# A change to a kernel

A Trainium2 kernel in Tile for eight cores. Each change is traced through the code before it is run; then its result is given, and at the end why.

## The inputs

From the reference program:

~~~python
D_MODEL = 1024
BATCH = 1
SEQ = 256
DEPTH = 2
GRID_W = 64
CTX_LEN = 256
EPS = 1e-6
ROPE_THETA = 10000.0
Q_BLOCK = 128
N_MOD = 6
CHUNK = 128
A_GROUPS = 4
A_WIDTH = 512
A_HEAD = A_WIDTH // A_GROUPS
B_WIDTH = 512
POOL_WINDOWS = (2, 4, 8, 16)
B_GROUP = B_WIDTH // len(POOL_WINDOWS)
AB_IN = 2 * A_WIDTH + B_WIDTH
AB_OUT = A_WIDTH + B_WIDTH
HEAD_DIM = 64
C_HEADS = 8
C_KV_HEADS = 2
C_Q = C_HEADS * HEAD_DIM
C_KV = C_KV_HEADS * HEAD_DIM
D_HEADS = 8
D_NOPE = 64
D_ROPE = 32
D_V = 64
Q_RANK = 384
KV_RANK = 256
OFF_KC = C_Q
OFF_VC = OFF_KC + C_KV
OFF_CQ = OFF_VC + C_KV
OFF_CKV = OFF_CQ + Q_RANK
OFF_KR = OFF_CKV + KV_RANK
CD_IN = OFF_KR + D_ROPE
CD_OUT = C_HEADS * HEAD_DIM + D_HEADS * D_V
D_FF = 2816
N_EXPERTS = 8
TOP_K = 2
D_FF_EXPERT = 2816
kernel_name = "hybrid_diffusion_prefix_trunk"
_drawn_inputs = setup_float32
def setup_float32(seed: int = 0) -> dict:
    key = jax.random.key(0)
    ks = iter(jax.random.split(key, 32))
    n_even = (DEPTH + 1) // 2
    n_odd = DEPTH // 2
    D = D_MODEL
    def nrm(shape, scale):
        return scale * jax.random.normal(next(ks), shape, jnp.float32)
    def gain(shape):
        return 1.0 + 0.1 * jax.random.normal(next(ks), shape, jnp.float32)
    return {
        "x": nrm((BATCH, SEQ, D), 1.0),
        "c": nrm((BATCH, D), 1.0),
        "ctx": nrm((BATCH, CTX_LEN, D), 1.0),
        "c_ctx": nrm((D,), 1.0),
        "ada_w": nrm((DEPTH, D, N_MOD * D), D ** -0.5),
        "ada_b": nrm((DEPTH, N_MOD * D), 0.02),
        "ab_w_in": nrm((n_even, D, AB_IN), D ** -0.5),
        "a_v_gain": gain((n_even, A_WIDTH)),
        "a_w_s": nrm((n_even, A_GROUPS, CHUNK, CHUNK), CHUNK ** -0.5),
        "a_b_s": gain((n_even, A_GROUPS, CHUNK)),
        "b_w_pool": nrm((n_even, len(POOL_WINDOWS), B_GROUP, B_GROUP), B_GROUP ** -0.5),
        "b_scale": gain((n_even, B_WIDTH)),
        "ab_w_out": nrm((n_even, AB_OUT, D), AB_OUT ** -0.5),
        "ffn_w_gate": nrm((n_even, D, D_FF), D ** -0.5),
        "ffn_w_up": nrm((n_even, D, D_FF), D ** -0.5),
        "ffn_w_down": nrm((n_even, D_FF, D), D_FF ** -0.5),
        "cd_w_in": nrm((n_odd, D, CD_IN), D ** -0.5),
        "c_q_gain": gain((n_odd, HEAD_DIM)),
        "c_k_gain": gain((n_odd, HEAD_DIM)),
        "d_cq_gain": gain((n_odd, Q_RANK)),
        "d_ckv_gain": gain((n_odd, KV_RANK)),
        "d_w_uq": nrm((n_odd, Q_RANK, D_HEADS * (D_NOPE + D_ROPE)), Q_RANK ** -0.5),
        "d_w_ukv": nrm((n_odd, KV_RANK, D_HEADS * (D_NOPE + D_V)), KV_RANK ** -0.5),
        "cd_w_out": nrm((n_odd, CD_OUT, D), CD_OUT ** -0.5),
        "moe_router": nrm((n_odd, D, N_EXPERTS), D ** -0.5),
        "moe_w_gate": nrm((n_odd, N_EXPERTS, D, D_FF_EXPERT), D ** -0.5),
        "moe_w_up": nrm((n_odd, N_EXPERTS, D, D_FF_EXPERT), D ** -0.5),
        "moe_w_down": nrm((n_odd, N_EXPERTS, D_FF_EXPERT, D), D_FF_EXPERT ** -0.5),
        "final_gain": gain((D,)),
    }
def setup_float32(seed=0):
    import zlib
    import numpy as np
    out = dict(_drawn_inputs(seed))
    spreads = {}
    factors = {'c_q_gain': 8.0, 'c_k_gain': 7.016, 'd_cq_gain': 3.794}
    for name, (base, spread) in spreads.items():
        noise = np.random.default_rng([zlib.crc32(name.encode()), seed]).standard_normal(out[name].shape)
        drawn = base * np.exp(spread * noise) if base else spread * noise
        out[name] = __import__('jax').numpy.asarray(drawn.astype(out[name].dtype))
    for name, factor in factors.items():
        out[name] = (out[name] * factor).astype(out[name].dtype)
    return out
def setup_inputs():
    return {k: jnp.asarray(v).astype(jnp.bfloat16) for k, v in setup_float32(0).items()}
~~~

## The kernel

This version passes the check below. Parts that the changes do not touch are left out, as marked.

~~~python
import numpy as np
import concourse.bass as bass
from concourse import mybir
BF = mybir.dt.bfloat16
F32 = mybir.dt.float32
H = mybir.dt.float16
I32 = mybir.dt.int32
ACT = mybir.ActivationFunctionType
OP = mybir.AluOpType
AX = mybir.AxisListType
G = [list(range(8))]
A8 = ("core_a", "core_b", "hbm")
EPS = 1e-6
NE = 8
FS = 352
MT = [(0, 128), (128, 128), (256, 96)]
MX = [0, 128, 224]
def input_shard_spec():
    return {
        "ada_w": (None, None, A8),
        "ada_b": (None, A8),
        "a_w_s": (None, None, ("core_b", "hbm"), None),
# ... lines 23 to 45 left out
def _rope(rot):
    ax = rot // 2
    t = np.arange(256)
    inv = 10000.0 ** (-np.arange(0, ax, 2, dtype=np.float32) / ax)
    ang = np.concatenate([(t // 64)[:, None] * inv, (t % 64)[:, None] * inv], -1).astype(np.float32)
    return np.cos(ang), np.sin(ang)
# ... lines 52 to 64 left out
def kernel(tc, ins, outs):
    nc = tc.nc
    V, S, T, P = nc.vector, nc.scalar, nc.tensor, nc.gpsimd
# ... lines 68 to 72 left out
    def sbpool(name, **kw):
        p = tc.sbuf_pool(name=name, bufs=1, **kw)
        es.append(p)
        return p.__enter__()
    wp = sbpool("wts")
    pers = sbpool("pers")
    cur = [pers]
    def phase(name):
        if cur[0] is not pers:
            es.pop().__exit__(None, None, None)
        cur[0] = sbpool(name, reuse_waits="tile") if name else pers
    psp = tc.psum_pool(name="ps", bufs=8)
    pp = psp.__enter__()
    def bank(dt=F32):
        return pp.tile([128, 512 if dt == F32 else 1024], dt, name="bank", tag="bank")
    PERS = set("idh zero iota1 iotaf eps dum xc s16a s16b vrow rtb gqk rtr ident triu onesD ones1 ct cth sil silf vec mine0 mine1 mt0 mt1 mods0 mods1 "
               "sc1_0 sc2_0 sc1_1 sc2_1 xT tmp sq hN rb h2 h1 rtf hb hm lg top nv0 ex".split())
    nrs = [0]
    def table(f, src=None):
        S.activation(dum[:], eps[0:1, 0:1] if src is None else src, f, bias=eps[0:1, 0:1], scale=0.0)
    def rsq(dst, src, after=None):
        nrs[0] += 1
        t = at(list(dst.shape), F32, f"rsq{nrs[0]}")
        i = S.activation(t[:], src, ACT.Sqrt, bias=eps[0:dst.shape[0], 0:1])
        if after is not None:
            tc.add_manual_dep(i.ins, after.ins.name, NOSYNC, reason="table order")
        V.reciprocal(dst, t[:])
    def wt(shape, off, name):
        return wp.tile(shape, BF, name=name, tag=name, offset=off)
    def at(shape, dt, name, **kw):
        return (pers if name in PERS else cur[0]).tile(shape, dt, name=name, tag=name, **kw)
    phase("ph_ab")
# ... lines 105 to 109 left out
    dum = at([1, 1], F32, "dum")
    bulk = []
    NOSYNC = mybir.DependencyInfo(mybir.DependencyClass.NoSync, mybir.DependencyReason.DATA)
    SYNC = mybir.DependencyInfo(mybir.DependencyClass.Sync, mybir.DependencyReason.DATA)
    gate = [None]
    def ldw(out, in_):
        i = ld(out=out, in_=in_)
        if gate[0] is not None:
            tc.add_manual_dep(i.ins, gate[0].ins.name, SYNC, reason="bulk load behind the exchange")
        if len(bulk) >= 2:
            tc.add_manual_dep(i.ins, bulk[-2].ins.name, SYNC, reason="bulk load depth")
        bulk.append(i)
    xd, cd_ = ins["x"], ins["ctx"]
    vrow = at([64, 128], BF, "vrow")
    la = nc.scalar.dma_start
    GU = 11328
    DN = 6144
    w_ada0 = wt([128, 8, 768], 40960, "w_ada0")
    w_in = [wt([128, 8, 512], 8192 * i, f"w_in{i}") for i in range(3)]
    w_out = wt([128, 8, 1024], 24576, "w_out")
    w_fg = wt([128, 8, FS], 5 * GU, "w_fg")
    w_fu = wt([128, 8, FS], 5 * GU + 5632, "w_fu")
    w_fd = wt([128, 3, 1024], 6 * GU, "w_fd")
    w_ada1 = wt([128, 8, 768], 6 * GU + DN, "w_ada1")
# ... lines 134 to 136 left out
    w_ukv = wt([128, 2, 1024], 8 * GU + 44032, "w_ukv")
    def kp(src):
        return src.rearrange("(k p) n -> p k n", p=128)
    ada = ins["ada_w"]
# ... lines 141 to 145 left out
    def rows(p):
        return (nc.s_assert_within(32 * p - 8 + 8 * ((7 - p) // 7), 0, 216), nc.s_assert_within(32 * p, 0, 224),
                nc.s_assert_within(32 * p + 32 - 8 * (p // 7), 0, 248), nc.s_assert_within(128 * (p // 4), 0, 128))
    def vload(a, b, src, q=nc.scalar.dma_start):
        q(out=vrow[a:b, :], in_=src.rearrange("(k p) -> k p", p=128))
    ld(out=cm32[:], in_=c_mat[:])
# ... lines 152 to 157 left out
    for v, (q, src, p, tt) in enumerate(((ld, xd, pid, tx), (la, cd_, apid, tcx))):
# ... lines 159 to 167 left out
    vload(51, 53, ins["d_ckv_gain"][0, :])
    table(ACT.Tanh, None)
    win = ins["ab_w_in"]
    def ld_in(i):
        for h in range(2):
            ldw(out=w_in[i][:, 4 * h:4 * h + 4, :], in_=kp(win[0, 512 * h:512 * h + 512, 512 * i:512 * i + 512]))
    w_gu = [wt([128, 16 * FS], e * GU, f"w_gu{e}") for e in range(NE)]
    w_dn = [wt([128, 3, 1024], 8 * GU + e * DN, f"w_dn{e}") for e in range(NE)]
    def ld_down(dst, src):
        ldw(out=dst[:, 0:2, :], in_=src[0:256, :].rearrange("(m p) n -> p m n", p=128))
        ldw(out=dst[0:96, 2, :], in_=src[256:352, :])
    def ld_gu(es_):
        for e in es_:
            for a, nm in enumerate(("moe_w_gate", "moe_w_up")):
                ldw(out=w_gu[e][:, 8 * FS * a:8 * FS * a + 8 * FS].rearrange("p (k n) -> p k n", k=8), in_=kp(ins[nm][0, e]))
    ld_in(1)
    ws = at([32, 4, 128], BF, "ws")
    la(out=ws[:], in_=ins["a_w_s"][0].rearrange("g p q -> p g q"))
    bsb = at([128, 4, 32], BF, "bsb")
    la(out=bsb[:], in_=ins["a_b_s"][0:1].flatten().partition_broadcast(128).rearrange("a (g p) -> a g p", g=4))
    wpl = at([128, 4, 128], BF, "wpl")
    la(out=wpl[:], in_=ins["b_w_pool"][0].rearrange("g i o -> i g o"))
    ptf = at([96, 4, 64], F32, "ptf")
    ld(out=ptf[:], in_=c_pool[bass.ds(pid, 1), :, :, :].rearrange("a p g t -> (a p) g t"))
    ident = at([128, 128], BF, "ident")
    V.tensor_copy(ident[:], cm32[:, 0:128])
    idh = at([128, 128], H, "idh")
# ... lines 195 to 199 left out
    zero = at([128, 128], BF, "zero")
    V.memset(zero[:], 0.0)
    ones1 = at([128, 128], BF, "ones1")
    V.memset(ones1[:], 1.0)
    iota1 = at([128, 256], BF, "iota1")
    P.iota(iota1[:], [[1, 256]], base=1, channel_multiplier=0, allow_small_or_imprecise_dtypes=True)
    iotaf = at([128, 512], H, "iotaf")
# ... lines 207 to 225 left out
    vgain, bscale, fgain = vec[:, 32:36], vec[:, 36:40], vec[:, 40:48]
    def warm(n, after, bk_=None):
        ps = bank() if bk_ is None else bk_
        for i in range(n):
            m_ = T.matmul(ps[:], zero[:], iotaf[:], start=True, stop=True)
            tc.add_manual_dep(m_.ins, after.ins.name, SYNC, reason="clock keep-alive")
    def ada_mods(l, w):
# ... lines 233 to 246 left out
        M = every[:].rearrange("p r (i v) -> p (r i) v", v=2)
# ... lines 248 to 252 left out
    def xchg(out, in_, **kw):
        with tc.collective(replica_groups=G, shared_outs=[out], sems=1) as cc:
            (recv,) = cc.sems
            inc = cc.remote_dma_broadcast_einops(out, in_, remote_sem=recv, **kw)
            gate[0] = cc.last_trigger
            cc.wait_inc(recv, inc, acquire=[out])
    def xchg2(outs_, ins_, **kw):
        with tc.collective(replica_groups=G, shared_outs=[o[:] for o in outs_], sems=2) as cc:
            incs = [cc.remote_dma_broadcast_einops(o[:], i, remote_sem=r, **kw) for o, i, r in zip(outs_, ins_, cc.sems)]
            gate[0] = cc.last_trigger
            for o, r, n in zip(outs_, cc.sems, incs):
                cc.wait_inc(r, n, acquire=[o[:]])
    def gather(out, in_, pat, **kw):
        xchg(out, in_, repeat=pat, **kw)
    def a2a(out, in_, pat="R p S f -> S p R f"):
        xchg(out, in_, rearrange=pat)
# ... lines 269 to 280 left out
    tiles = [(tx, 128), (tcx, 128), (th, 96)]
# ... lines 282 to 286 left out
    pst = bank(BF)
# ... lines 288 to 310 left out
        pst = bank(H)
# ... lines 312 to 315 left out
    table(ACT.Gelu, rst[0:1, 0:1])
    def mod1(k, v, h_, src, eng):
        sc, sh = m0["sc1"][:, k, v:v + 1], m0["sh1"][:, k, v:v + 1]
        if eng:
            S.activation(h_[:, k, v, :], src, ACT.Identity, bias=sh, scale=sc)
        else:
            V.tensor_scalar(h_[:, k, v, :], src, sc, sh, OP.mult, OP.add)
# ... lines 323 to 379 left out
    def vb(a):
        return a.unsqueeze(3).to_broadcast([128, 8, 2, 32])
    def v4(a):
        return a.rearrange("p k (v t) -> p k v t", v=2)
    last = [None]
# ... lines 385 to 387 left out
    rb = at([128, 64], F32, "rb")
    def resid(pss_, g, n=64, sc=None, st=None):
        st = bank() if st is None else st
        for h in (0, 4):
            q = slice(h, h + 4)
            pv = pss_[h // 4][:, 0:4 * n].rearrange("p (k t) -> p k t", k=4)
            if n == 64:
                o, a = [z.rearrange("p k (v t) -> p k v t", v=2) for z in (tmp[:, q, :], pv)]
                V.tensor_mul(o, a, g[:, q, :].unsqueeze(3).to_broadcast([128, 4, 2, 32]))
            else:
                V.tensor_mul(tmp[:, q, 0:32], pv, g[:, q, 0:1].to_broadcast([128, 4, 32]))
            last[0] = V.tensor_add(xT[:, q, 0:n], xT[:, q, 0:n], tmp[:, q, 0:n])
            S.activation(sq[:, q, 0:n], xT[:, q, 0:n], ACT.Square)
            for k in range(h, h + 4):
                T.matmul(st[:, 0:n], onesD[:], sq[:, k, 0:n], start=(k == 0), stop=(k == 7))
        if n == 64:
            V.tensor_mul(v4(xc[:]), v4(xT[:]), vb(sc[:]))
        else:
            V.tensor_mul(xc[:, :, 0:32], xT[:, :, 0:32], sc[:, :, 0:1].to_broadcast([128, 8, 32]))
        rsq(rb[:, 0:n], st[:, 0:n])
        V.tensor_mul(hN[:, :, 0:n], xc[:, :, 0:n], rb[:, 0:n].unsqueeze(1).to_broadcast([128, 8, n]))
    def shift(out, sh, n=64):
        if n == 64:
            last[0] = V.tensor_add(v4(out[:]), v4(hN[:]), vb(sh))
        else:
            V.tensor_add(hN[:, :, 0:n], hN[:, :, 0:n], sh[:, :, 0:1].to_broadcast([128, 8, 32]))
# ... lines 414 to 433 left out
    for i, nm in enumerate(("c_q_gain", "c_k_gain")):
# ... lines 435 to 438 left out
    rtr = at([128, 8, 8], BF, "rtr")
# ... lines 440 to 451 left out
    m1 = ada_mods(1, w_ada1)
# ... lines 453 to 455 left out
    for hf in range(2):
# ... lines 457 to 471 left out
    for hf in range(2):
        ps = bank()
        for r in range(8):
            T.matmul(ps[:, 0:256], idh[:], fr[hf][:, r, :], start=(r == 0), stop=(r == 7))
        psf.append(ps)
    phase("ph_l1")
    tabs = at([64, 2, 10, 64], H, "tabs")
    for h0, hn, gi in ((0, 8, 0), (8, 2, 2)):
        for z in range(2):
            P.tensor_mul(tabs[:, z, h0:h0 + hn, :], rtb[:, 64 * z:64 * z + 64].unsqueeze(1).to_broadcast([64, hn, 64]),
                         gqk[:, gi + z, :].unsqueeze(1).to_broadcast([64, hn, 64]))
    h1 = at([128, 8, 64], H, "h1")
    resid(psf, m0["g2"], 64, m1["sc1"])
    shift(h1, m1["sh1"])
    zp = []
    for a, b in ((1152, 1440), (768, 1152), (512, 768), (0, 512)):
        ps = bank()
        for k in range(8):
# ... lines 490 to 493 left out
    st1 = at([64, 12], F32, "st1")
    junk = at([64, 384], BF, "junk1")
    sqz = at([64, 10, 64], F32, "sqz")
    krs = at([64, 32], F32, "krs")
# ... lines 498 to 503 left out
    S.copy(out=krs[:], in_=zA[:, 256:288])
    S.activation(sqz[:, 8:10, :], zC[:, 0:128].rearrange("p (h d) -> p h d", d=64), ACT.Square, scale=0.125)
    S.activation(sqz[:, 0:8, :], zD.rearrange("p (h d) -> p h d", d=64), ACT.Square, scale=0.125)
    pst = bank(H)
# ... lines 508 to 526 left out
    S.copy(out=pk[:, :, 128:192].rearrange("p (a b) d -> p a b d", a=2),
           in_=zC[:, 128:256].rearrange("p (a d) -> p a d", a=2).unsqueeze(2).to_broadcast([64, 2, 4, 64]))
# ... lines 529 to 544 left out
    def rt(a, b):
        return rtb[:, a:b].unsqueeze(1).to_broadcast([64, 4, b - a])
    for a in range(2):
# ... lines 548 to 550 left out
        V.tensor_mul(qr[:, q4, 1, :], qd[a][:, :, 64:96], rt(128, 160))
        S.copy(out=pk[:, q4, 192:256], in_=qd[a][:, :, 0:64])
        S.copy(out=pk[:, q4, 384:448], in_=kvp[a][:, :, 64:128])
        pi = V.tensor_copy(pk[:, q4, 288:352], kvp[a][:, :, 0:64])
    V.tensor_add(pk[:, :, 256:288], qr[:, :, 0, :], qr[:, :, 1, :])
    rk = at([64, 8, 448], H, "rk")
    table(ACT.Exp, st1[0:1, 0:1])
    a2a(rk[:], pk[:])
    warm(8, pi)
    ld_gu(range(2, 5))
    v2 = at([128, 4, 128], H, "v2")
    for i, vo in enumerate((128, 384)):
        for b in range(2):
            P.tensor_copy(v2[64 * b:64 * b + 64, :, 64 * i:64 * i + 64], rk[:].rearrange("p (c b) f -> p c b f", b=2)[:, :, b, vo:vo + 64])
    pq = bank(H)
    for r in range(8):
        T.transpose(pq[:, 64 * r:64 * r + 64], rk[:, r, 0:128], idh[0:64, 0:64])
    qT = [at([64, 256], H, "qT0"), at([96, 256], H, "qT1")]
    kT = [at([64, 512], H, "kT0"), at([96, 512], H, "kT1")]
    V.tensor_copy(qT[0][:].rearrange("p (r t) -> p r t", r=8), pq[0:64, 0:512].rearrange("p (r t) -> p r t", r=8)[:, :, 0:32])
    S.copy(out=kT[0][:], in_=pq[64:128, 0:512])
# ... lines 572 to 576 left out
    S.copy(out=kT[1][:], in_=pk_[0:96, 0:512])
# ... lines 578 to 594 left out
    for c in range(4):
# ... lines 596 to 601 left out
        if b:
            S.copy(out=prT[c][:].rearrange("p r q -> p (r q)"), in_=pt_[:, 0:512])
        else:
            V.tensor_copy(prT[c][:].rearrange("p r q -> p (r q)"), pt_[:, 0:512])
        for r in range(4):
            T.matmul(pso[64 * i:64 * i + 64, 128 * b:128 * b + 128], v2[:, r, 64 * i:64 * i + 64], prT[c][:, r, :], start=(r == 0), stop=(r == 3), skip_group_check=True)
        if b:
            V.tensor_copy(oT[64 * i:64 * i + 64].rearrange("p r t -> p (r t)"), pso[64 * i:64 * i + 64, 0:256])
    ro = at([128, 8, 32], H, "ro")
    table(ACT.Sqrt, pr[3][0:1, 0:1])
    a2a(ro[:], oT[:])
    ld_gu(range(5, 7))
    pm2 = [bank(), bank()]
    for j in range(8):
        for r in range(8):
            T.matmul(pm2[j // 4][:, 32 * (j % 4):32 * (j % 4) + 32], w_co[:, r, 128 * j:128 * j + 128], ro[:, r, :], start=(r == 0), stop=(r == 7), skip_group_check=True)
    resid(pm2, m1["g1"], 32, m1["sc2"])
    table(ACT.Exp, rb[0:1, 0:1])
    shift(None, m1["sh2"], 32)
    rtf = at([128, 8, 8], F32, "rtf")
    V.tensor_copy(rtf[:], rtr[:])
    psl = bank()
    for k in range(8):
        T.matmul(psl[0:32, 0:8], hN[:, k, 0:32], rtf[:, k, :], start=(k == 0), stop=(k == 7))
    hb = at([128, 8, 32], H, "hb")
    S.copy(out=hb[:], in_=hN[:, :, 0:32])
    pst = bank(H)
    for k in range(8):
        T.transpose(pst[0:32, 128 * k:128 * k + 128], hb[:, k, :], idh[:])
    hm = at([32, 1032], H, "hm")
    S.copy(out=hm[:, 0:512], in_=pst[0:32, 0:512])
    V.tensor_copy(hm[:, 512:1024], pst[0:32, 512:1024])
    lg = at([32, 8], F32, "lg")
    V.tensor_copy(lg[:], psl[0:32, 0:8])
    top = at([32, 8], F32, "top")
    V.max(top[:], lg[:])
    nv0 = at([32, 2], F32, "nv0")
    V.tensor_scalar_mul(nv0[:, 0:1], top[:, 0:1], -1.0)
    ex = at([32, 8], F32, "ex")
    S.activation(ex[:], lg[:], ACT.Exp, bias=nv0[:, 0:1])
    V.tensor_scalar(lg[:], lg[:], top[:, 1:2], None, OP.is_ge)
    V.tensor_mul(lg[:], lg[:], ex[:])
    V.tensor_reduce(nv0[:, 1:2], lg[:], AX.X, OP.add)
    V.reciprocal(nv0[:, 1:2], nv0[:, 1:2])
    V.tensor_scalar_mul(hm[:, 1024:1032], lg[:], nv0[:, 1:2])
    phase("ph_moe")
    hall = at([128, 2, 1032], H, "hall")
    gather(hall[:], hm[:], "R (p b) f -> S (R p) b f", sizes={"b": 2})
    ld_gu(range(7, 8))
    for e in range(NE):
        src = ins["moe_w_down"][0, e]
        ldw(out=w_dn[e][:, 0:2, :], in_=src[0:256, :].rearrange("(m p) n -> p m n", p=128))
        ldw(out=w_dn[e][:, 2, :], in_=src[224:352, :])
    psp.__exit__(None, None, None)
    with tc.psum_pool(name="mps", bufs=1) as mp:
        bk = [mp.tile([128, 512], F32, name=f"bk{i}", tag=f"bk{i}") for i in range(8)]
        def half(i):
            return bk[i][:].rearrange("p (a n) -> p a n", a=2)
        for i in range(8):
            T.matmul(bk[i][:], zero[:], iotaf[:], start=True, stop=True)
        gt = at([128, 2, 8], F32, "gt")
        V.tensor_copy(gt[:], hall[:, :, 1024:1032])
        mk = at([128, 2, 8], BF, "mk")
        V.tensor_scalar(mk[:], gt[:], 0.0, None, OP.is_gt)
        mkf = at([128, 2, 8], F32, "mkf")
        V.tensor_copy(mkf[:], mk[:])
        rkp = bk[7][:, 0:24].rearrange("p (a e) -> p a e", a=3)
        T.matmul(rkp[:, 0, :], triu[:], mk[:, 0, :], start=True, stop=True, skip_group_check=True)
        T.matmul(rkp[:, 1, :], ones1[:], mk[:, 0, :], start=True, stop=False, skip_group_check=True)
        T.matmul(rkp[:, 1, :], triu[:], mk[:, 1, :], start=False, stop=True, skip_group_check=True)
        T.matmul(rkp[:, 2, :], ones1[:], mk[:, 0, :], start=True, stop=False, skip_group_check=True)
        T.matmul(rkp[:, 2, :], ones1[:], mk[:, 1, :], start=False, stop=True, skip_group_check=True)
        r1 = at([128, 2, 8], F32, "r1")
        V.scalar_tensor_tensor(r1[:], rkp[:, 0:2, :], 1.0, mkf[:], OP.add, OP.mult)
        cnt = at([128, 8], F32, "cnt")
        V.tensor_copy(cnt[:], rkp[:, 2, :])
        cum = at([128, 9], F32, "cum")
        V.memset(cum[:, 0:1], 0.0)
        one8 = at([128, 8], F32, "one8")
        V.memset(one8[:], 1.0)
        V.tensor_tensor_scan(cum[:, 1:9], one8[:], cnt[:], 0.0, OP.mult, OP.add)
        ri = at([1, 16], I32, "ri")
        V.tensor_scalar(ri[:, 0:8], cnt[0:1, :], 1.0, 256.0, OP.max, OP.min)
        V.tensor_scalar_min(ri[:, 8:16], cum[0:1, 0:8], 512.0)
        smt = at([128, 4, 256], H, "smt")
        yc = [at([128, 2, 768], H, f"yc{i}") for i in range(4)]
        sub = tc.sbuf_pool(name="sub1", bufs=1, reuse_waits="tile")
        cur[0] = sub.__enter__()
        pe_t = [at([128, 2, 256], BF, f"pe{e}") for e in range(4)]
        def onehot(e):
            V.tensor_scalar(pe_t[e % 4][:, 0, :], iota1[:], r1[:, 0, e:e + 1], None, OP.is_equal)
            P.tensor_scalar(pe_t[e % 4][:, 1, :], iota1[:], r1[:, 1, e:e + 1], None, OP.is_equal)
        onehot(0)
        onehot(1)
        why = "the counts are clamped to 1..256 and the starts to 0..512 just before the load"
        def vals(eng, a, b, hi):
            return nc.values_load_multi_w_load_instructions(ri[0:1, a:b], engines=[eng], min_val=1 if a == 0 else 0, max_val=hi,
                                                            skip_runtime_bounds_check_because=why)[1]
        ET = mybir.EngineType
        regs = {}
        for nm, eng, et in (("pe", T, ET.PE), ("act", S, ET.Activation), ("dve", V, ET.DVE)):
            ns = vals(et, 0, 8, 256)
            for h in (0, 4):
                pat = [[(1, v)] if nm == "pe" else [(1, v), (256, 2)] for v in ns[h:h + 4]]
                for z in range(0, 4, 4 if nm == "pe" else 2):
                    w = 4 if nm == "pe" else 2
                    eng.move_shape([eng.shape_register(h + z + q) for q in range(w)], pat[z:z + w])
            regs[nm] = [eng.shape_register(q) for q in range(8)]
        ost = vals(ET.DVE, 8, 16, 512) + vals(ET.Activation, 8, 16, 512)
        hg = [at([128, 8, 256], BF, f"hg{i}") for i in range(2)]
        fa = at([128, NE, 3, 256], BF, "fa")
        def do_gather(e):
            for j in range(4):
                pb = half(j % 2)
                for a in range(2):
                    k = 2 * j + a
                    for b in range(2):
                        T.matmul(pb[:, a, :].shape_from_register(regs["pe"][e]), hall[:, b, 128 * k:128 * k + 128],
                                 pe_t[e % 4][:, b, :].shape_from_register(regs["pe"][e]), start=(b == 0), stop=(b == 1), skip_group_check=True)
                dst = hg[e % 2][:, 2 * j:2 * j + 2, :]
                if j != 2:
                    S.activation(dst.shape_from_register(regs["act"][e]), pb.shape_from_register(regs["act"][e]), ACT.Copy)
                else:
                    V.tensor_scalar(dst.shape_from_register(regs["dve"][e]), pb.shape_from_register(regs["dve"][e]), 1.0, None, OP.mult)
        sgm = [at([128, 256], F32, f"sgm{i}") for i in range(2)]
        def do_gu(e):
            for m, o in enumerate(MX):
                pb = half(4 + m)
                for a in range(2):
                    for k in range(8):
                        T.matmul(pb[:, a, :].shape_from_register(regs["pe"][e]), w_gu[e][:, (8 * a + k) * FS + o:(8 * a + k) * FS + o + 128],
                                 hg[e % 2][:, k, :].shape_from_register(regs["pe"][e]), start=(k == 0), stop=(k == 7), skip_group_check=True)
                s_ = sgm[m % 2]
                S.activation(s_[:], pb[:, 0, :], ACT.Silu)
                V.tensor_mul(fa[:, e, m, :], s_[:], pb[:, 1, :])
            P.memset(fa[0:32, e, 2, :], 0.0)
        nd = [0]
        def do_down(e):
            for i in range(4):
                pb = half((2, 3, 7)[nd[0] % 3])
                nd[0] += 1
                for a in range(2):
                    j = 2 * i + a
                    for m in range(3):
                        T.matmul(pb[:, a, :].shape_from_register(regs["pe"][e]), w_dn[e][:, m, 128 * j:128 * j + 128],
                                 fa[:, e, m, :].shape_from_register(regs["pe"][e]), start=(m == 0), stop=(m == 2), skip_group_check=True)
                dst = yc[i][:, :, bass.ds(ost[8 * (i % 2) + e], 256)]
                if i % 2:
                    S.copy(out=dst, in_=pb)
                else:
                    V.tensor_copy(dst, pb)
        table(ACT.Silu, ex[0:1, 0:1])
        cp = at([128, 2, 8], F32, "cp")
        chi = at([128, 2, 4], F32, "chi")
        scm = at([128, 2, 512], H, "scm")
        scl = at([128, 512], H, "scl")
        do_gather(0)
        for e in range(NE):
            if e + 2 < NE:
                onehot(e + 2)
            if e + 1 < NE:
                do_gather(e + 1)
            do_gu(e)
            if e:
                do_down(e - 1)
            if e == 4:
                V.tensor_add(cp[:], r1[:], cum[:, 0:8].unsqueeze(1).to_broadcast([128, 2, 8]))
                V.tensor_mul(cp[:], cp[:], mkf[:])
                V.tensor_reduce(chi[:, :, 0:1], cp[:], AX.X, OP.max)
                V.tensor_reduce(chi[:, :, 1:2], cp[:], AX.X, OP.add)
                V.tensor_sub(chi[:, :, 1:2], chi[:, :, 1:2], chi[:, :, 0:1])
                V.tensor_tensor(cp[:], cp[:], chi[:, :, 0:1].to_broadcast([128, 2, 8]), OP.is_equal)
                V.tensor_mul(cp[:], cp[:], gt[:])
                V.tensor_reduce(chi[:, :, 2:3], cp[:], AX.X, OP.add)
                V.tensor_reduce(chi[:, :, 3:4], gt[:], AX.X, OP.add)
                V.tensor_sub(chi[:, :, 3:4], chi[:, :, 3:4], chi[:, :, 2:3])
                for b in range(2):
                    P.tensor_scalar(scm[:, b, :], iotaf[:], chi[:, b, 0:1], chi[:, b, 2:3], OP.is_equal, OP.mult)
                    P.tensor_scalar(scl[:], iotaf[:], chi[:, b, 1:2], chi[:, b, 3:4], OP.is_equal, OP.mult)
                    P.tensor_add(scm[:, b, :], scm[:, b, :], scl[:])
        b7 = bk[0][:].bitcast(H).rearrange("p (s t) -> p s t", s=4)
        for s in range(4):
            for b in range(2):
                T.transpose(b7[:, s, 128 * b:128 * b + 128], scm[:, b, 128 * s:128 * s + 128], idh[:])
        S.copy(out=smt[:], in_=b7)
        do_down(NE - 1)
        sub.__exit__(None, None, None)
        sub = tc.sbuf_pool(name="sub2", bufs=1, reuse_waits="tile")
        cur[0] = sub.__enter__()
        ys = [at([128, 4, 512], H, f"ys{h}") for h in range(2)]
        part2 = [at([128, 8, 4, 32], H, f"part2{h}") for h in range(2)]
        yr = [at([128, 8, 128], H, f"yr{h}") for h in range(2)]
        for hf in range(2):
            for s in range(4):
                pb = bk[(1, 4, 5, 6)[s]][:].bitcast(H)[:, 512 * hf:512 * hf + 512]
                for j in range(4):
                    T.transpose(pb[:, 128 * j:128 * j + 128], yc[2 * hf + j // 2][:, j % 2, 128 * s:128 * s + 128], idh[:])
                if s % 2:
                    S.copy(out=ys[hf][:, s, :], in_=pb)
                else:
                    V.tensor_copy(ys[hf][:, s, :], pb)
            for j in range(4):
                pb = bk[(0, 2, 3, 7)[j]][:, 256 * hf:256 * hf + 256]
                for s in range(4):
                    T.matmul(pb, ys[hf][:, s, 128 * j:128 * j + 128], smt[:, s, :], start=(s == 0), stop=(s == 3), skip_group_check=True)
                src = pb.rearrange("p (b s t) -> p s t b", b=2, s=8)
                dst = part2[hf][:, :, j, :].rearrange("p s (t b) -> p s t b", b=2)
                if j % 2:
                    S.copy(out=dst, in_=src)
                else:
                    pi = V.tensor_copy(dst, src)
        xchg2(yr, [p[:].rearrange("p s j t -> p s (j t)") for p in part2], rearrange="R p S f -> S p R f")
        warm(8, pi, bk[1])
        for hf in range(2):
            for r in range(8):
                T.matmul(bk[4 + hf][:, 0:128], idh[:], yr[hf][:, r, :], start=(r == 0), stop=(r == 7))
        table(ACT.Sqrt, fa[0:1, 7, 2, 0:1])
        resid([bk[4], bk[5]], m1["g2"], 32, fgain.unsqueeze(2), bk[6])
        hmo = [at([32, 512], BF, f"hmo{h}") for h in range(2)]
        oall = [wt([32, 8, 512], 8192 * h, f"oall{h}") for h in range(2)]
        for hf in range(2):
            pb = bk[2 + hf][:]
            S.copy(out=hb[:, 4 * hf:4 * hf + 4, :], in_=hN[:, 4 * hf:4 * hf + 4, 0:32])
            pb = pb.bitcast(H)
            for k in range(4):
                T.transpose(pb[0:32, 128 * k:128 * k + 128], hb[:, 4 * hf + k, :], idh[:])
            if hf:
                V.tensor_copy(hmo[hf][:], pb[0:32, 0:512])
            else:
                S.copy(out=hmo[hf][:], in_=pb[0:32, 0:512])
        xchg2(oall, [h[:] for h in hmo], repeat="R p f -> S p R f")
        for hf, q in enumerate((nc.sync, nc.scalar)):
            q.dma_start(out=outs[0][0, :, 512 * hf:512 * hf + 512].rearrange("(r p) f -> p r f", r=8), in_=oall[hf][:])
        sub.__exit__(None, None, None)
# ... lines 836 to 838 left out
~~~

## The check

Each version is built for the chip and then run in the instruction-level simulator with its race detector on. The run must end, and the outputs must be finite and agree with the reference within bounds. A version can fail by a data race, a semaphore race, a deadlock, NaN or inf, wrong values, a read of memory that it has not written, or a refusal by the build. The simulator fills memory that was never written with NaN and refuses most reads of bytes that still belong to an earlier tile. Tile gives a tile its slot at its first write; tiles of one tag take their slots in the order in which the code first writes them, while other ready work may be reordered; a deadlock over slots is found when the kernel is built. The race detector takes semaphore waits and drains, with what follows from them, as order. Queue order serves between TensorE's matmuls and transposes, except in the row-tile case below; on another engine it does not order a compute instruction's write after an earlier compute instruction's read, whatever the distance. It also counts as data races, when nothing orders them, two engines on one PSUM bank and 32-partition quadrant, reads included; two matmuls from different row tiles of one tiling mode into one bank and quadrant; and two Pool instructions in which different Q7 cores both read or both write the same 16 partitions, the cores being counted from each operand's start partition. A wait on an engine's compute instruction covers its earlier compute instructions. Most reads of SBUF or PSUM bytes last written under another tensor's name are refused, padding included.

## Change 1, to the kernel above

~~~diff
--- before.py
+++ after.py
@@ -97,8 +97,8 @@
         if after is not None:
             tc.add_manual_dep(i.ins, after.ins.name, NOSYNC, reason="table order")
         V.reciprocal(dst, t[:])
-    def wt(shape, off, name):
-        return wp.tile(shape, BF, name=name, tag=name, offset=off)
+    def wt(shape, off, name, dt=BF):
+        return wp.tile(shape, dt, name=name, tag=name, offset=off)
     def at(shape, dt, name, **kw):
         return (pers if name in PERS else cur[0]).tile(shape, dt, name=name, tag=name, **kw)
     phase("ph_ab")
@@ -112,12 +112,13 @@
     NOSYNC = mybir.DependencyInfo(mybir.DependencyClass.NoSync, mybir.DependencyReason.DATA)
     SYNC = mybir.DependencyInfo(mybir.DependencyClass.Sync, mybir.DependencyReason.DATA)
     gate = [None]
+    depth = [2]
     def ldw(out, in_):
         i = ld(out=out, in_=in_)
         if gate[0] is not None:
             tc.add_manual_dep(i.ins, gate[0].ins.name, SYNC, reason="bulk load behind the exchange")
-        if len(bulk) >= 2:
-            tc.add_manual_dep(i.ins, bulk[-2].ins.name, SYNC, reason="bulk load depth")
+        if len(bulk) >= depth[0]:
+            tc.add_manual_dep(i.ins, bulk[-depth[0]].ins.name, SYNC, reason="bulk load depth")
         bulk.append(i)
     xd, cd_ = ins["x"], ins["ctx"]
     vrow = at([64, 128], BF, "vrow")
@@ -176,9 +177,10 @@
     def ld_down(dst, src):
         ldw(out=dst[:, 0:2, :], in_=src[0:256, :].rearrange("(m p) n -> p m n", p=128))
         ldw(out=dst[0:96, 2, :], in_=src[256:352, :])
-    def ld_gu(es_):
+    def ld_gu(es_, parts=(0, 1)):
         for e in es_:
-            for a, nm in enumerate(("moe_w_gate", "moe_w_up")):
+            for a in parts:
+                nm = ("moe_w_gate", "moe_w_up")[a]
                 ldw(out=w_gu[e][:, 8 * FS * a:8 * FS * a + 8 * FS].rearrange("p (k n) -> p k n", k=8), in_=kp(ins[nm][0, e]))
     ld_in(1)
     ws = at([32, 4, 128], BF, "ws")
@@ -483,6 +485,9 @@
     h1 = at([128, 8, 64], H, "h1")
     resid(psf, m0["g2"], 64, m1["sc1"])
     shift(h1, m1["sh1"])
+    rtf = at([128, 8, 8], F32, "rtf")
+    ci = P.tensor_copy(rtf[:], rtr[:])
+    tc.add_manual_dep(ci.ins, last[0].ins.name, NOSYNC, reason="late load")
     zp = []
     for a, b in ((1152, 1440), (768, 1152), (512, 768), (0, 512)):
         ps = bank()
@@ -557,7 +562,8 @@
     table(ACT.Exp, st1[0:1, 0:1])
     a2a(rk[:], pk[:])
     warm(8, pi)
-    ld_gu(range(2, 5))
+    ld_gu([2, 3])
+    ld_gu([4], [0])
     v2 = at([128, 4, 128], H, "v2")
     for i, vo in enumerate((128, 384)):
         for b in range(2):
@@ -610,7 +616,9 @@
     ro = at([128, 8, 32], H, "ro")
     table(ACT.Sqrt, pr[3][0:1, 0:1])
     a2a(ro[:], oT[:])
-    ld_gu(range(5, 7))
+    ld_gu([4], [1])
+    ld_gu([5])
+    ld_gu([6], [0])
     pm2 = [bank(), bank()]
     for j in range(8):
         for r in range(8):
@@ -618,8 +626,6 @@
     resid(pm2, m1["g1"], 32, m1["sc2"])
     table(ACT.Exp, rb[0:1, 0:1])
     shift(None, m1["sh2"], 32)
-    rtf = at([128, 8, 8], F32, "rtf")
-    V.tensor_copy(rtf[:], rtr[:])
     psl = bank()
     for k in range(8):
         T.matmul(psl[0:32, 0:8], hN[:, k, 0:32], rtf[:, k, :], start=(k == 0), stop=(k == 7))
@@ -630,7 +636,7 @@
         T.transpose(pst[0:32, 128 * k:128 * k + 128], hb[:, k, :], idh[:])
     hm = at([32, 1032], H, "hm")
     S.copy(out=hm[:, 0:512], in_=pst[0:32, 0:512])
-    V.tensor_copy(hm[:, 512:1024], pst[0:32, 512:1024])
+    S.copy(out=hm[:, 512:1024], in_=pst[0:32, 512:1024])
     lg = at([32, 8], F32, "lg")
     V.tensor_copy(lg[:], psl[0:32, 0:8])
     top = at([32, 8], F32, "top")
@@ -639,59 +645,67 @@
     V.tensor_scalar_mul(nv0[:, 0:1], top[:, 0:1], -1.0)
     ex = at([32, 8], F32, "ex")
     S.activation(ex[:], lg[:], ACT.Exp, bias=nv0[:, 0:1])
-    V.tensor_scalar(lg[:], lg[:], top[:, 1:2], None, OP.is_ge)
-    V.tensor_mul(lg[:], lg[:], ex[:])
+    V.scalar_tensor_tensor(lg[:], lg[:], top[:, 1:2], ex[:], OP.is_ge, OP.mult)
     V.tensor_reduce(nv0[:, 1:2], lg[:], AX.X, OP.add)
     V.reciprocal(nv0[:, 1:2], nv0[:, 1:2])
     V.tensor_scalar_mul(hm[:, 1024:1032], lg[:], nv0[:, 1:2])
+    table(ACT.Silu, hm[0:1, 1024:1025])
     phase("ph_moe")
     hall = at([128, 2, 1032], H, "hall")
     gather(hall[:], hm[:], "R (p b) f -> S (R p) b f", sizes={"b": 2})
-    ld_gu(range(7, 8))
-    for e in range(NE):
+    depth[0] = 4
+    def ld_dn(e):
         src = ins["moe_w_down"][0, e]
         ldw(out=w_dn[e][:, 0:2, :], in_=src[0:256, :].rearrange("(m p) n -> p m n", p=128))
         ldw(out=w_dn[e][:, 2, :], in_=src[224:352, :])
+    for e in range(2):
+        ld_dn(e)
+    ld_gu([6], [1])
+    for e in range(2, 4):
+        ld_dn(e)
+    ld_gu([7])
+    for e in range(4, 8):
+        ld_dn(e)
     psp.__exit__(None, None, None)
     with tc.psum_pool(name="mps", bufs=1) as mp:
         bk = [mp.tile([128, 512], F32, name=f"bk{i}", tag=f"bk{i}") for i in range(8)]
         def half(i):
             return bk[i][:].rearrange("p (a n) -> p a n", a=2)
-        for i in range(8):
+        for i in (2, 3):
+            V.memset(bk[i][:], 0.0)
+        for i in (4, 5, 6, 7):
             T.matmul(bk[i][:], zero[:], iotaf[:], start=True, stop=True)
-        gt = at([128, 2, 8], F32, "gt")
-        V.tensor_copy(gt[:], hall[:, :, 1024:1032])
         mk = at([128, 2, 8], BF, "mk")
-        V.tensor_scalar(mk[:], gt[:], 0.0, None, OP.is_gt)
-        mkf = at([128, 2, 8], F32, "mkf")
-        V.tensor_copy(mkf[:], mk[:])
-        rkp = bk[7][:, 0:24].rearrange("p (a e) -> p a e", a=3)
+        V.tensor_scalar(mk[:], hall[:, :, 1024:1032], 0.0, None, OP.is_gt)
+        rkp = bk[0][:, 0:24].rearrange("p (a e) -> p a e", a=3)
+        T.matmul(rkp[:, 2, :], ones1[:], mk[:, 0, :], start=True, stop=False, skip_group_check=True)
+        T.matmul(rkp[:, 2, :], ones1[:], mk[:, 1, :], start=False, stop=True, skip_group_check=True)
         T.matmul(rkp[:, 0, :], triu[:], mk[:, 0, :], start=True, stop=True, skip_group_check=True)
         T.matmul(rkp[:, 1, :], ones1[:], mk[:, 0, :], start=True, stop=False, skip_group_check=True)
         T.matmul(rkp[:, 1, :], triu[:], mk[:, 1, :], start=False, stop=True, skip_group_check=True)
-        T.matmul(rkp[:, 2, :], ones1[:], mk[:, 0, :], start=True, stop=False, skip_group_check=True)
-        T.matmul(rkp[:, 2, :], ones1[:], mk[:, 1, :], start=False, stop=True, skip_group_check=True)
+        ri = at([1, 16], I32, "ri")
+        V.tensor_scalar(ri[:, 0:8], rkp[0:1, 2, :], 1.0, 256.0, OP.max, OP.min)
         r1 = at([128, 2, 8], F32, "r1")
-        V.scalar_tensor_tensor(r1[:], rkp[:, 0:2, :], 1.0, mkf[:], OP.add, OP.mult)
+        V.scalar_tensor_tensor(r1[:], rkp[:, 0:2, :], 1.0, mk[:], OP.add, OP.mult)
         cnt = at([128, 8], F32, "cnt")
-        V.tensor_copy(cnt[:], rkp[:, 2, :])
-        cum = at([128, 9], F32, "cum")
-        V.memset(cum[:, 0:1], 0.0)
-        one8 = at([128, 8], F32, "one8")
-        V.memset(one8[:], 1.0)
-        V.tensor_tensor_scan(cum[:, 1:9], one8[:], cnt[:], 0.0, OP.mult, OP.add)
-        ri = at([1, 16], I32, "ri")
-        V.tensor_scalar(ri[:, 0:8], cnt[0:1, :], 1.0, 256.0, OP.max, OP.min)
-        V.tensor_scalar_min(ri[:, 8:16], cum[0:1, 0:8], 512.0)
+        cnti = V.tensor_copy(cnt[:], rkp[:, 2, :])
         smt = at([128, 4, 256], H, "smt")
         yc = [at([128, 2, 768], H, f"yc{i}") for i in range(4)]
         sub = tc.sbuf_pool(name="sub1", bufs=1, reuse_waits="tile")
         cur[0] = sub.__enter__()
         pe_t = [at([128, 2, 256], BF, f"pe{e}") for e in range(4)]
         def onehot(e):
-            V.tensor_scalar(pe_t[e % 4][:, 0, :], iota1[:], r1[:, 0, e:e + 1], None, OP.is_equal)
-            P.tensor_scalar(pe_t[e % 4][:, 1, :], iota1[:], r1[:, 1, e:e + 1], None, OP.is_equal)
+            for b in range(2):
+                V.tensor_scalar(pe_t[e % 4][:, b, :], iota1[:], r1[:, b, e:e + 1], None, OP.is_equal)
         onehot(0)
+        gt = at([128, 2, 8], F32, "gt")
+        mkf = at([128, 2, 8], F32, "mkf")
+        cum = at([128, 9], F32, "cum")
+        V.memset(cum[:, 0:1], 0.0)
+        one8 = at([128, 8], F32, "one8")
+        V.memset(one8[:], 1.0)
+        V.tensor_tensor_scan(cum[:, 1:9], one8[:], cnt[:], 0.0, OP.mult, OP.add)
+        V.tensor_scalar_min(ri[:, 8:16], cum[0:1, 0:8], 512.0)
         onehot(1)
         why = "the counts are clamped to 1..256 and the starts to 0..512 just before the load"
         def vals(eng, a, b, hi):
@@ -710,117 +724,142 @@
         ost = vals(ET.DVE, 8, 16, 512) + vals(ET.Activation, 8, 16, 512)
         hg = [at([128, 8, 256], BF, f"hg{i}") for i in range(2)]
         fa = at([128, NE, 3, 256], BF, "fa")
-        def do_gather(e):
-            for j in range(4):
-                pb = half(j % 2)
-                for a in range(2):
-                    k = 2 * j + a
-                    for b in range(2):
-                        T.matmul(pb[:, a, :].shape_from_register(regs["pe"][e]), hall[:, b, 128 * k:128 * k + 128],
-                                 pe_t[e % 4][:, b, :].shape_from_register(regs["pe"][e]), start=(b == 0), stop=(b == 1), skip_group_check=True)
-                dst = hg[e % 2][:, 2 * j:2 * j + 2, :]
-                if j != 2:
-                    S.activation(dst.shape_from_register(regs["act"][e]), pb.shape_from_register(regs["act"][e]), ACT.Copy)
-                else:
-                    V.tensor_scalar(dst.shape_from_register(regs["dve"][e]), pb.shape_from_register(regs["dve"][e]), 1.0, None, OP.mult)
+        def gather_mm(e, j):
+            pb = half(j % 2)
+            for a in range(2):
+                k = 2 * j + a
+                for b in range(2):
+                    T.matmul(pb[:, a, :].shape_from_register(regs["pe"][e]), hall[:, b, 128 * k:128 * k + 128],
+                             pe_t[e % 4][:, b, :].shape_from_register(regs["pe"][e]), start=(b == 0), stop=(b == 1), skip_group_check=True)
+            dst = hg[e % 2][:, 2 * j:2 * j + 2, :]
+            if j % 2 == 0:
+                S.activation(dst.shape_from_register(regs["act"][e]), pb.shape_from_register(regs["act"][e]), ACT.Copy)
+            else:
+                V.tensor_scalar(dst.shape_from_register(regs["dve"][e]), pb.shape_from_register(regs["dve"][e]), 1.0, None, OP.mult)
         sgm = [at([128, 256], F32, f"sgm{i}") for i in range(2)]
-        def do_gu(e):
-            for m, o in enumerate(MX):
-                pb = half(4 + m)
-                for a in range(2):
-                    for k in range(8):
-                        T.matmul(pb[:, a, :].shape_from_register(regs["pe"][e]), w_gu[e][:, (8 * a + k) * FS + o:(8 * a + k) * FS + o + 128],
-                                 hg[e % 2][:, k, :].shape_from_register(regs["pe"][e]), start=(k == 0), stop=(k == 7), skip_group_check=True)
-                s_ = sgm[m % 2]
-                S.activation(s_[:], pb[:, 0, :], ACT.Silu)
-                V.tensor_mul(fa[:, e, m, :], s_[:], pb[:, 1, :])
-            P.memset(fa[0:32, e, 2, :], 0.0)
+        def gu_mm(e, m):
+            o = MX[m]
+            pb = half(4 + m)
+            for a in range(2):
+                for k in range(8):
+                    T.matmul(pb[:, a, :].shape_from_register(regs["pe"][e]), w_gu[e][:, (8 * a + k) * FS + o:(8 * a + k) * FS + o + 128],
+                             hg[e % 2][:, k, :].shape_from_register(regs["pe"][e]), start=(k == 0), stop=(k == 7), skip_group_check=True)
+            s_ = sgm[m % 2]
+            S.activation(s_[:], pb[:, 0, :], ACT.Silu)
+            V.tensor_mul(fa[:, e, m, :], s_[:], pb[:, 1, :])
+            if m == 2:
+                V.memset(fa[0:32, e, 2, :], 0.0)
         nd = [0]
-        def do_down(e):
-            for i in range(4):
-                pb = half((2, 3, 7)[nd[0] % 3])
-                nd[0] += 1
-                for a in range(2):
-                    j = 2 * i + a
-                    for m in range(3):
-                        T.matmul(pb[:, a, :].shape_from_register(regs["pe"][e]), w_dn[e][:, m, 128 * j:128 * j + 128],
-                                 fa[:, e, m, :].shape_from_register(regs["pe"][e]), start=(m == 0), stop=(m == 2), skip_group_check=True)
-                dst = yc[i][:, :, bass.ds(ost[8 * (i % 2) + e], 256)]
-                if i % 2:
-                    S.copy(out=dst, in_=pb)
-                else:
-                    V.tensor_copy(dst, pb)
-        table(ACT.Silu, ex[0:1, 0:1])
+        def down_mm(e, i):
+            pb = half((2, 3, 7)[nd[0] % 3])
+            nd[0] += 1
+            for a in range(2):
+                j = 2 * i + a
+                for m in range(3):
+                    T.matmul(pb[:, a, :].shape_from_register(regs["pe"][e]), w_dn[e][:, m, 128 * j:128 * j + 128],
+                             fa[:, e, m, :].shape_from_register(regs["pe"][e]), start=(m == 0), stop=(m == 2), skip_group_check=True)
+            dst = yc[i][:, :, bass.ds(ost[8 * (i % 2) + e], 256)]
+            if i % 2:
+                S.copy(out=dst, in_=pb)
+            else:
+                V.tensor_copy(dst, pb)
         cp = at([128, 2, 8], F32, "cp")
         chi = at([128, 2, 4], F32, "chi")
         scm = at([128, 2, 512], H, "scm")
         scl = at([128, 512], H, "scl")
-        do_gather(0)
+        for j in range(4):
+            gather_mm(0, j)
+        P.tensor_copy(gt[:], hall[:, :, 1024:1032])
+        P.tensor_copy(mkf[:], mk[:])
+        P.tensor_tensor(cp[:], r1[:], cum[:, 0:8].unsqueeze(1).to_broadcast([128, 2, 8]), OP.add)
+        P.tensor_mul(cp[:], cp[:], mkf[:])
         for e in range(NE):
             if e + 2 < NE:
                 onehot(e + 2)
-            if e + 1 < NE:
-                do_gather(e + 1)
-            do_gu(e)
-            if e:
-                do_down(e - 1)
-            if e == 4:
-                V.tensor_add(cp[:], r1[:], cum[:, 0:8].unsqueeze(1).to_broadcast([128, 2, 8]))
-                V.tensor_mul(cp[:], cp[:], mkf[:])
+            if e == 1:
                 V.tensor_reduce(chi[:, :, 0:1], cp[:], AX.X, OP.max)
                 V.tensor_reduce(chi[:, :, 1:2], cp[:], AX.X, OP.add)
-                V.tensor_sub(chi[:, :, 1:2], chi[:, :, 1:2], chi[:, :, 0:1])
+                V.tensor_reduce(chi[:, :, 3:4], gt[:], AX.X, OP.add)
+                P.tensor_sub(chi[:, :, 1:2], chi[:, :, 1:2], chi[:, :, 0:1])
                 V.tensor_tensor(cp[:], cp[:], chi[:, :, 0:1].to_broadcast([128, 2, 8]), OP.is_equal)
-                V.tensor_mul(cp[:], cp[:], gt[:])
+                P.tensor_mul(cp[:], cp[:], gt[:])
+            if e == 2:
                 V.tensor_reduce(chi[:, :, 2:3], cp[:], AX.X, OP.add)
-                V.tensor_reduce(chi[:, :, 3:4], gt[:], AX.X, OP.add)
-                V.tensor_sub(chi[:, :, 3:4], chi[:, :, 3:4], chi[:, :, 2:3])
+                P.tensor_sub(chi[:, :, 3:4], chi[:, :, 3:4], chi[:, :, 2:3])
                 for b in range(2):
                     P.tensor_scalar(scm[:, b, :], iotaf[:], chi[:, b, 0:1], chi[:, b, 2:3], OP.is_equal, OP.mult)
                     P.tensor_scalar(scl[:], iotaf[:], chi[:, b, 1:2], chi[:, b, 3:4], OP.is_equal, OP.mult)
                     P.tensor_add(scm[:, b, :], scm[:, b, :], scl[:])
-        b7 = bk[0][:].bitcast(H).rearrange("p (s t) -> p s t", s=4)
-        for s in range(4):
-            for b in range(2):
-                T.transpose(b7[:, s, 128 * b:128 * b + 128], scm[:, b, 128 * s:128 * s + 128], idh[:])
-        S.copy(out=smt[:], in_=b7)
-        do_down(NE - 1)
-        sub.__exit__(None, None, None)
-        sub = tc.sbuf_pool(name="sub2", bufs=1, reuse_waits="tile")
-        cur[0] = sub.__enter__()
-        ys = [at([128, 4, 512], H, f"ys{h}") for h in range(2)]
-        part2 = [at([128, 8, 4, 32], H, f"part2{h}") for h in range(2)]
-        yr = [at([128, 8, 128], H, f"yr{h}") for h in range(2)]
+            more = e + 1 < NE
+            gu_mm(e, 0)
+            if more:
+                gather_mm(e + 1, 0)
+                gather_mm(e + 1, 1)
+            gu_mm(e, 1)
+            if e:
+                down_mm(e - 1, 0)
+                down_mm(e - 1, 1)
+            gu_mm(e, 2)
+            if more:
+                gather_mm(e + 1, 2)
+                gather_mm(e + 1, 3)
+            if e:
+                down_mm(e - 1, 2)
+                down_mm(e - 1, 3)
+            if e == NE - 1:
+                b7 = bk[0][:].bitcast(H).rearrange("p (s t) -> p s t", s=4)
+                for s in range(4):
+                    for b in range(2):
+                        T.transpose(b7[:, s, 128 * b:128 * b + 128], scm[:, b, 128 * s:128 * s + 128], idh[:])
+                S.copy(out=smt[:], in_=b7)
+        ys = [wt([128, 4, 512], 2 * GU + 4096 * h, f"ys{h}", H) for h in range(2)]
+        part2 = [wt([128, 8, 4, 32], 2 * GU + 8192 + 2048 * h, f"part2{h}", H) for h in range(2)]
+        yr = [wt([128, 8, 128], 4 * GU + 2048 * h, f"yr{h}", H) for h in range(2)]
+        def slots(hf, s, bi):
+            pb = bk[bi][:].bitcast(H)[:, 512 * (s % 2):512 * (s % 2) + 512]
+            for j in range(4):
+                T.transpose(pb[:, 128 * j:128 * j + 128], yc[2 * hf + j // 2][:, j % 2, 128 * s:128 * s + 128], idh[:])
+            if s % 2:
+                S.copy(out=ys[hf][:, s, :], in_=pb)
+            else:
+                V.tensor_copy(ys[hf][:, s, :], pb)
+        def scat(hf, j):
+            return bk[(4, 5, 6, 1)[j]][:, 256 * hf:256 * hf + 256]
+        def scatter(hf, ss):
+            for j in range(4):
+                for s in ss:
+                    T.matmul(scat(hf, j), ys[hf][:, s, 128 * j:128 * j + 128], smt[:, s, :], start=False, stop=(s == 3), skip_group_check=True)
+        for j in range(4):
+            T.matmul(bk[(4, 5, 6, 1)[j]][:], zero[:], iotaf[:], start=True, stop=False, skip_group_check=True)
         for hf in range(2):
-            for s in range(4):
-                pb = bk[(1, 4, 5, 6)[s]][:].bitcast(H)[:, 512 * hf:512 * hf + 512]
-                for j in range(4):
-                    T.transpose(pb[:, 128 * j:128 * j + 128], yc[2 * hf + j // 2][:, j % 2, 128 * s:128 * s + 128], idh[:])
-                if s % 2:
-                    S.copy(out=ys[hf][:, s, :], in_=pb)
-                else:
-                    V.tensor_copy(ys[hf][:, s, :], pb)
+            slots(hf, 0, 0)
+            slots(hf, 1, 0)
+        for i in range(4):
+            down_mm(NE - 1, i)
+        for hf in range(2):
+            scatter(hf, (0, 1))
+        for hf in range(2):
+            slots(hf, 2, (2, 7)[hf])
+            slots(hf, 3, (2, 7)[hf])
+            scatter(hf, (2, 3))
             for j in range(4):
-                pb = bk[(0, 2, 3, 7)[j]][:, 256 * hf:256 * hf + 256]
-                for s in range(4):
-                    T.matmul(pb, ys[hf][:, s, 128 * j:128 * j + 128], smt[:, s, :], start=(s == 0), stop=(s == 3), skip_group_check=True)
-                src = pb.rearrange("p (b s t) -> p s t b", b=2, s=8)
+                src = scat(hf, j).rearrange("p (b s t) -> p s t b", b=2, s=8)
                 dst = part2[hf][:, :, j, :].rearrange("p s (t b) -> p s t b", b=2)
                 if j % 2:
                     S.copy(out=dst, in_=src)
                 else:
                     pi = V.tensor_copy(dst, src)
         xchg2(yr, [p[:].rearrange("p s j t -> p s (j t)") for p in part2], rearrange="R p S f -> S p R f")
-        warm(8, pi, bk[1])
+        warm(8, pi, bk[3])
         for hf in range(2):
             for r in range(8):
-                T.matmul(bk[4 + hf][:, 0:128], idh[:], yr[hf][:, r, :], start=(r == 0), stop=(r == 7))
+                T.matmul(bk[(0, 2)[hf]][:, 0:128], idh[:], yr[hf][:, r, :], start=(r == 0), stop=(r == 7))
         table(ACT.Sqrt, fa[0:1, 7, 2, 0:1])
-        resid([bk[4], bk[5]], m1["g2"], 32, fgain.unsqueeze(2), bk[6])
+        resid([bk[0], bk[2]], m1["g2"], 32, fgain.unsqueeze(2), bk[7])
         hmo = [at([32, 512], BF, f"hmo{h}") for h in range(2)]
         oall = [wt([32, 8, 512], 8192 * h, f"oall{h}") for h in range(2)]
         for hf in range(2):
-            pb = bk[2 + hf][:]
+            pb = bk[3 + hf][:]
             S.copy(out=hb[:, 4 * hf:4 * hf + 4, :], in_=hN[:, 4 * hf:4 * hf + 4, 0:32])
             pb = pb.bitcast(H)
             for k in range(4):
~~~

### Trace

1. The diff, in order.
 - `wt` takes a dtype; `ldw` uses `depth[0]`; `ld_gu` takes `parts`.
 - `rtf` is written on Pool after `shift(h1, ...)`.
 - The w_gu4 and w_gu6 loads are split; w_dn loads are interleaved, with depth 4.
 - `hm[:, 512:1024]` is copied by ScalarE; mask and product are fused; the Silu table call moves up to here and reads `hm`.
 - Banks: memsets on 2 and 3, zero matmuls on 4 to 7, `rkp` moves from bank 7 to bank 0.
 - gt, mkf, cum and one8 move to `sub1`; `onehot` is all VectorE.
 - The expert loop is split into pieces; the combine arithmetic moves to e = 1 and 2, partly on Pool.
 - ys, part2 and yr move into `wts`; `sub2` is gone.
 - The scatter accumulates onto zeroed banks 4, 5, 6, 1, and the zeroing and the first `slots` calls come before the last down projection; the tail uses banks 0, 2, 7, 3, 4.

2. Loads. Does the split omit any part? w_gu4 gets [0], then [1]; w_gu5 both; w_gu6 [0], then [1]; w_gu7 both; w_gu2 and w_gu3 both. w_dn runs over 0..1, 2..3, 4..7. All halves are present before their readers. With depth 4, `bulk[-4]` only loosens throttling; data waits come from tile tracking.

3. `rtf` is in PERS. `P.tensor_copy(rtf[:], rtr[:])` is SBUF to SBUF, legal on Pool, and the router matmul reads it later under the same name. `last[0]` is the VectorE add set in `shift` with n = 64, so it exists.

4. Router tail. `(lg >= top1) * ex` equals the old two instructions. `table(ACT.Silu, hm[0:1, 1024:1025])` reads a column written on the line before, with scale 0.0. The two ScalarE copies read one bank from one engine. `psl` is another bank.

5. Uninitialised PSUM: banks 0 and 1 lose their full initial matmul. Does anything read them wholly? `gather_mm` writes columns 0..n-1 and 256..256+n-1, and both evacuations read shape (1,n),(256,2), the same columns. `rkp` reads columns 0..23 after five matmuls cover them. `b7` is 4 x 256 fp16 = 1024, a full bank written by 8 transposes. Bank 1 later gets a full 512-column zero matmul. Whole-width reads in `gu_mm` use banks 4, 5, 6; in `down_mm` 2, 3, 7; all six are filled first. A VectorE fp32 memset in PSUM is a 4-byte write, legal. Nothing unwritten is read.

6. `rkp` groups share bank 0. Each group finishes before the next `start=True`: region 2 (two matmuls), region 0, region 1. The Trainium skill's PSUM page says `first_mm` clears bits and not data, so finished sums stay. The reads (ri, r1, cnt) precede gather(0,0) in code, on a tracked bank. `r1` has one PSUM input and one SBUF tensor input, legal on VectorE. mk holds 0 or 1 exactly in bf16.

7. Moved names. cum and one8 are written before the scan; ri[8:16] is written before `ost` loads it. gt and mkf are written by Pool after gather(0), before `P.tensor_mul(cp, cp, mkf)` and the e = 1 reduce. Pool operands all start at partition 0 and span 128, so each core keeps its own 16 partitions. None is in PSUM. At e = 1: max, sum, gate sum, difference, equality, product; at e = 2 the product is reduced, then scm is built. The values match the old ones.

8. Loop by hand. e = 0: onehot(2), gu(0,0), gather(1,0..1), gu(0,1), gu(0,2), gather(1,2..3). e = 4: onehot(6) goes into pe_t[2], whose user, gather(2), was traced at e = 1. gather(5) fills hg[1] while gu(4) reads hg[0]. down(3) follows in pairs. e = 7: no gather, down(6), then b7. Column tiles m = 0..2 of fa are written before down(e). The memset of fa[0:32, e, 2] follows the multiply, and it zeroes rows that repeat columns 224..255.

9. Early slot reads: `slots(hf, 0, 0)` and `slots(hf, 1, 0)` read yc columns 0..255 before `down_mm(7, i)`. Can expert 7 own any of them? Its start is cum[7] = 512 - count7 with two experts per token, and count7 is at most 256, so the start is at least 256. A lower total would need a second gate that underflows fp16, a logit gap near 17, implausible for these scales. Columns 0..255 are therefore final after expert 6. Each expert writes 256 columns and starts differ by at most 256, so no hole exists. Columns 256..511 are read after down(7). The largest end is 512 + 256 = 768, inside yc.

10. Scatter banks. `T.matmul(bk[(4, 5, 6, 1)[j]][:], zero, iotaf, start=True)` sets the bits and zeroes all 512 columns. Later matmuls have `start=False`, so they add. Who writes these banks in between? slots uses 0, 2, 7; down(7) has nd = 28..31, hence banks 3, 7, 2, 3. None clears 4, 5, 6 or 1. Each of the eight 256-column regions gets s = 0..3 exactly once. Evacuation of hf 0 against hf 1 matmuls in one bank is serialized by bank tracking. The slots transposes do not accumulate; each fp16 half is 512 aligned elements.

11. Weight-region tiles. GU = 11328. ys: 22656..30848. part2: 30848..34944. yr: 45312..49408. No overlap among them; oall occupies 0..16384. Beneath lie w_gu2, w_gu3 and w_gu4, whose last readers are gu(2), gu(3), gu(4). Can a peer write yr while this core still reads w_gu4? `shared_outs` with tracked release covers it, as a broadcast output in this pool already does with oall over w_gu0 and w_gu1; moreover each peer's part2 data comes much later. ys is fully written per s, part2 per j, before being read.

12. Space. Removing sub2 leaves hmo in sub1: 2 x 1024 B more at the peak, while gt, mkf, cum and one8 merely move. wts still ends at 8 x 11328 + 8 x 6144 = 139776. ph_moe plus sub1 come to about 50.7 KB. The persistent tiles are partly unprinted, so the total cannot be formed; growth is 2 KiB.

13. Tail. warm uses bank 3 after its down copies; yr sums go to banks 0 and 2; st is bank 7; the output transposes use 3 and 4, whose earlier readers are tracked. `fa[0:1, 7, 2, 0:1]` is read while sub1 is open. One exit of `sub` remains for one entry.

14. Weighing. No certain or probable fault appeared. The riskiest access is the early read of yc slots 0..255, closed by count7 <= 256 from the top-2 routing; next come the start=False scatters, closed by the full-bank zero matmuls. The small space growth leaves slight doubt. The forecast is a pass.

Verdict before the run: it passes the check (chance of passing: 83 in 100).

### Result

The version passed the check.

## Why change 1 passed

A near version deadlocked:

~~~text
concourse.bass_interp.DeadlockException: Deadlock detected!
Tile yr0_2450 (needed by I-2560, InstRemoteDMABroadcastHostgenTriggerAnt from kernel.py::262) is waiting for a slot of tag 'yr0' (without tag= or offset=, a tile's tag is its name) of pool 'wts' (bufs=1); live tiles on the bytes of that tag's free slots: part21_2449.
If tiles on the same bytes must be live at the same time, give one of them other bytes, for example with offset= or a larger ring window.
Core 0, ins I-2562, InstRemoteDMABroadcastHostgenTriggerAnt from kernel.py::263 deadlocked waiting for instruction I-2560, InstRemoteDMABroadcastHostgenTriggerAnt from kernel.py::262 to complete in instruction I-2562
[cut]
~~~

From that version to this one:

~~~diff
--- before.py
+++ after.py
@@ -815,5 +815,5 @@
         ys = [wt([128, 4, 512], 2 * GU + 4096 * h, f"ys{h}", H) for h in range(2)]
         part2 = [wt([128, 8, 4, 32], 2 * GU + 8192 + 2048 * h, f"part2{h}", H) for h in range(2)]
-        yr = [wt([128, 8, 128], 3 * GU + 2048 * h, f"yr{h}", H) for h in range(2)]
+        yr = [wt([128, 8, 128], 4 * GU + 2048 * h, f"yr{h}", H) for h in range(2)]
         def slots(hf, s, bi):
             pb = bk[bi][:].bitcast(H)[:, 512 * (s % 2):512 * (s % 2) + 512]
@@ -829,5 +829,7 @@
             for j in range(4):
                 for s in ss:
-                    T.matmul(scat(hf, j), ys[hf][:, s, 128 * j:128 * j + 128], smt[:, s, :], start=(s == 0), stop=(s == 3), skip_group_check=True)
+                    T.matmul(scat(hf, j), ys[hf][:, s, 128 * j:128 * j + 128], smt[:, s, :], start=False, stop=(s == 3), skip_group_check=True)
+        for j in range(4):
+            T.matmul(bk[(4, 5, 6, 1)[j]][:], zero[:], iotaf[:], start=True, stop=False, skip_group_check=True)
         for hf in range(2):
             slots(hf, 0, 0)
~~~

The easiest place to break was the move of the exchange buffers into `wts` at hand-chosen offsets. Now `part2` fills 30848..34944 and `yr`, at `4 * GU + 2048 * h`, fills 45312..49408, so they share no byte.

In the near version `yr0` began at 33984 and ended at 36032, while `part21` held 32896..34944: 960 bytes in common. The message says `yr0`, needed by I-2560, waits for a slot whose bytes hold live `part21`, and that I-2562 waits for I-2560. Counted from the printed line numbers, line 262 is the `with tc.collective(...)` of `xchg2` and line 263 its `incs = [...]`, so I-2560 belongs to the opening of the collective and I-2562 is one of its two broadcasts; the message does not show which. The second broadcast reads `part21` and comes behind the same opening. The release of `part21` then needs that broadcast, which needs I-2560, which needs the release. The rule, from the message: tiles live together need different bytes.

The other differing lines close a value fault that the deadlock hid (not run). With `start=(s == 0)`, `scatter(1, (0, 1))` clears the bank's bits after `scatter(0, (0, 1))` has summed in its other half. The s = 2 matmul of half 0 then overwrites, and s = 0 and 1 are lost. The Trainium skill's PSUM page gives that rule: `first_mm` clears bits over the whole 2 KiB bank. The full-width zero matmul with `start=True`, then `start=False` throughout, keeps every sum.

On a chip. No chip run of this version is shown, and a pass in the simulator leaves that open.

The trace in hindsight. The forecast was right. Step 11 decided it: its ranges, recounted, are 22656..30848, 30848..34944 and 45312..49408, with "No overlap among them". Step 10 closed the accumulation by the full-bank zero matmuls, and its bank list for down(7), 3, 7, 2, 3, recounts. One count is short: step 12 gives the growth as 2 KiB, but the `rsq` tile of the last `resid`, [128, 32] in F32, also moves from `sub2` to `sub1`, which adds 128 bytes per partition. In step 11 "each peer's part2 data comes much later" is a guess about timing and orders nothing; the tracked release of the shared output was the reason that counts. Step 12 left the space total open because persistent tiles are unprinted; the passed build settles it. Step 14 ranked the early `yc` read first and did not name the `part2` and `yr` bytes as a slot-cycle risk, though step 11 had cleared them.

To carry over. When send and receive buffers of a paired exchange get hand-set offsets, add up their byte ranges: a receive tile on the bytes of a source that a later send still reads can deadlock the build. When accumulation groups in one PSUM bank are split and interleaved, check that no later `start=True` clears a group still open.
